# A change to a kernel

A Trainium2 kernel in Tile. Each change is traced through the code before it is run; then its result is given, and at the end why.

## The inputs

From the reference program:

~~~python
D_MODEL = 1024
BATCH = 1
SEQ = 512
DEPTH = 1
DEC_BATCH = 8
DEC_SEQ = 16
PAST_LEN = 256
CHUNK = 64
EPS = 1e-6
D_INNER = 2 * D_MODEL
SSD_HEAD_DIM = 64
SSD_HEADS = D_INNER // SSD_HEAD_DIM
SSD_GROUPS = 8
SSD_HPG = SSD_HEADS // SSD_GROUPS
SSD_STATE = 128
CONV_WIDTH = 4
CONV_DIM = D_INNER + 2 * SSD_GROUPS * SSD_STATE
SSD_NORM_GROUP = D_INNER // SSD_GROUPS
POOL_WINDOWS = (2, 4, 8, 16)
POOL_GROUPS = len(POOL_WINDOWS)
D_POOL = D_MODEL
POOL_GROUP_DIM = D_POOL // POOL_GROUPS
POOL_HIST = max(POOL_WINDOWS) - 1
D_FF = 4 * D_MODEL
N_BRANCH = 2
SPLIT_Z = D_INNER
SPLIT_XBC = SPLIT_Z + CONV_DIM
SPLIT_DT = SPLIT_XBC + SSD_HEADS
SPLIT_POOL = SPLIT_DT + D_POOL
D_IN_PROJ = SPLIT_POOL + N_BRANCH * D_MODEL
kernel_name = 'hybrid_ssd_pool_streaming_encoder_step'
~~~

The reference program's inputs, by name, type and shape:

~~~text
x_prompt: float32 [1, 512, 1024]
x_sample: float32 [8, 16, 1024]
state_ssm: float32 [1, 8, 32, 64, 128]
state_conv: float32 [1, 8, 3, 4096]
state_pool: float32 [1, 8, 15, 1024]
c_prompt: float32 [1, 1024]
c_sample: float32 [8, 1024]
w_ada: float32 [1, 1024, 6144]
b_ada: float32 [1, 6144]
g_pre_mix: float32 [1, 1024]
g_post_mix: float32 [1, 1024]
g_pre_mlp: float32 [1, 1024]
g_post_mlp: float32 [1, 1024]
w_in: float32 [1, 1024, 9248]
conv_w: float32 [1, 4, 4096]
conv_b: float32 [1, 4096]
dt_bias: float32 [1, 32]
a_log: float32 [1, 32]
d_skip: float32 [1, 32]
g_ssd_norm: float32 [1, 2048]
w_ssd_out: float32 [1, 2048, 1024]
w_pool_group: float32 [1, 4, 256, 256]
pool_scale: float32 [1, 1024]
w_o: float32 [1, 1024, 1024]
w_up: float32 [1, 1024, 4096]
w_down: float32 [1, 4096, 1024]
~~~

## The kernel

This version passes the check below. Parts that the changes do not touch are left out, as marked.

~~~python
from contextlib import ExitStack
import concourse.bass as bass
import concourse.tile as tile
from concourse import mybir
from concourse._compat import with_exitstack
F32 = mybir.dt.float32
F32R = mybir.dt.float32r
I32 = mybir.dt.int32
AF = mybir.ActivationFunctionType
ALU = mybir.AluOpType
PSUM = bass.MemoryType.PSUM
DRAM = bass.MemoryType.DRAM
D = 1024
DI = 2048
CD = 4096
NPROJ = 9248
DFF = 4096
EPS = 1e-6
NT = 5
TOK = 640
C_XBC = 2048
C_DT = 6144
C_POOL = 6176
C_GA = 7200
C_GB = 8224
CONST_PARTS = ("ident", "i4", "up", "us", "smp", "sms", "ones", "bm", "b4", "rc", "par")
def _const_layout():
    widths = dict(ident=128, i4=32, up=128, us=128, smp=128, sms=128, ones=128, bm=8, b4=4, rc=64, par=2)
    lay, o = {}, 0
    for n in CONST_PARTS:
        lay[n] = (o, o + widths[n])
        o += widths[n]
    return lay, o
CL, CW = _const_layout()
def _const_array():
# ... lines 36 to 40 left out
    parts = dict(
        ident=s == l, i4=(s % 32) == np.arange(32)[None, :], up=s <= l, us=(s <= l) & same, smp=s > l, sms=(s > l) & same,
        ones=np.ones((128, 128)), bm=(s // 16) == np.arange(8)[None, :],
        b4=((s // 16) % 4) == np.arange(4)[None, :], rc=np.broadcast_to(rc, (128, 64)),
        par=((s // 16) % 2) == np.arange(2)[None, :],
    )
# ... lines 47 to 54 left out
):
    nc = tc.nc
    V, S, T, G, Y = nc.vector, nc.scalar, nc.tensor, nc.gpsimd, nc.sync
    xin = [x_prompt[0, 128 * t:128 * (t + 1), :] for t in range(4)] + [x_sample.rearrange("b s d -> (b s) d")]
    yout = [y_prompt[0, 128 * t:128 * (t + 1), :] for t in range(4)] + [y_sample.rearrange("b s d -> (b s) d")]
    pp = ctx.enter_context(tc.tile_pool(name="persist", bufs=1))
    wp = ctx.enter_context(tc.tile_pool(name="weights", bufs=1))
    dp = ctx.enter_context(tc.tile_pool(name="scratch", bufs=1, space=DRAM))
    psb = ctx.enter_context(tc.tile_pool(name="psb", bufs=2, space=PSUM))
    pss = ctx.enter_context(tc.tile_pool(name="pss", bufs=4, space=PSUM))
    ident = pp.tile([128, 128], F32, name="ident")
    ada = pp.tile([128, 48, 9], F32, name="ada")
    cT = pp.tile([128, 8, 32], F32, name="cT")
    S1 = pp.tile([128, 8, 9], F32, name="S1")
    S2 = pp.tile([128, 8, 9], F32, name="S2")
    colf = pp.tile([128, 120], F32, name="colf")
    BADA, GPM, GPL, CB, GSN, PSC = 0, 48, 56, 64, 96, 112
    acs_d = dp.tile([5, 32, 128], F32, name="acs_d")
    dec_d = dp.tile([16, 2, 8], F32, name="dec_d")
    ms_d = dp.tile([8, 640], F32, name="ms_d")
    rs_d = dp.tile([8, 640], F32, name="rs_d")
    yg_d = dp.tile([16, 128, 640], F32, name="yg_d")
    ta_d = dp.tile([8, 128, 640], F32, name="ta_d")
    yp_d = dp.tile([8, 128, 640], F32, name="yp_d")
    bf_d = dp.tile([8, 128, 640], F32, name="bf_d")
    g_d = dp.tile([2, 9, 1024], F32, name="g_d")
    def bank(name):
        return pss.tile([128, 512], F32, tag="s", name=name)
    def big(name):
        return psb.tile([128, 1024], F32, tag="big", name=name)
    def raw(src, name, shape=None):
        r = wp.tile([128, 2048], F32, tag="raw", name=name, bufs=2)
        v = r if shape is None else r.rearrange(shape[0], **shape[1])
        if isinstance(src, (list, tuple)):
            for d, s in src:
                Y.dma_start(v[d], s)
        else:
            Y.dma_start(v, src)
        return v
    ring = {"n": 0, "extra": None}
    spare = {"slots": []}
    def split(src, shape, kw, first=True):
# ... lines 97 to 99 left out
        elif ring["extra"] is not None and ring["n"] % 5 == 3:
            h = ring["extra"].tile([128, 1024], F32R, tag="wxh", name="wxh", bufs=1).rearrange(shape, **kw)
            l = ring["extra"].tile([128, 1024], F32R, tag="wxl", name="wxl", bufs=1).rearrange(shape, **kw)
        else:
            h = wp.tile([128, 1024], F32R, tag="wh", name="wh", bufs=4).rearrange(shape, **kw)
            l = wp.tile([128, 1024], F32R, tag="wl", name="wl", bufs=4).rearrange(shape, **kw)
# ... lines 106 to 109 left out
    KF = ("p (k f) -> p k f", dict(k=8))
    def raw_cols(w, c0, name, n=256, k0=0):
        if n == 256:
            return raw(w[128 * k0:128 * k0 + 1024, c0:c0 + 256].rearrange("(k p) f -> p k f", p=128), name, KF)
        r = wp.tile([128, 2048], F32, tag="raw", name=name, bufs=2)
        v = r[:, :8 * n].rearrange("p (k f) -> p k f", k=8)
        Y.dma_start(v, w[128 * k0:128 * k0 + 1024, c0:c0 + n].rearrange("(k p) f -> p k f", p=128))
        return v
    def split_k(r3, i, first=True):
        return split(r3[:, :, 128 * i:128 * (i + 1)], *KF, first=first)
    PS0 = 256
    def reg(ps, g):
        return ps[:, 256:512] if g == 0 else ps[:, 512:896]
    def fmm(ps, w, act, ks, first, last, groups=(0, 1)):
        wh, wl = w
        (ah, al) = act
        n = len(ks)
        for i, (kw, ka) in enumerate(ks):
            for j, (ww, aa) in enumerate(((wh, ah), (wh, al), (wl, ah))):
                for g in groups:
                    T.matmul(reg(ps, g), ww[:, kw, :], aa[g][:, ka, :],
                             start=first and i == 0 and j == 0, stop=last and i == n - 1 and j == 2)
    def fmm_parts(parts, w, act, g):
        for k in range(8):
            for j, (ww, aa) in enumerate(((w[0], act[0]), (w[0], act[1]), (w[1], act[0]))):
                T.matmul(parts[g], ww[:, k, :], aa[g][:, k, :], start=k == 0 and j == 0, stop=k == 7 and j == 2)
    K8 = [(k, k) for k in range(8)]
    def tmp(tag, name):
        return pp.tile([128, 640], F32, tag=tag, name=name, bufs=2)
    def act_tiles(name):
        h = [pp.tile([128, 8, 256], F32R, tag="ah0", name=name + "h0"), pp.tile([128, 8, 384], F32R, tag="ah1", name=name + "h1")]
        l = [pp.tile([128, 8, 256], F32R, tag="al0", name=name + "l0"), pp.tile([128, 8, 384], F32R, tag="al1", name=name + "l1")]
        return h, l
    def tok_cols(a, t):
        return a[0][:, :, 128 * t:128 * (t + 1)] if t < 2 else a[1][:, :, 128 * (t - 2):128 * (t - 1)]
    def put(pair, k, src, tmp=None):
        h, l = pair
        for g, sl in ((0, slice(0, 256)), (1, slice(256, 640))):
            S.copy(h[g][:, k, :], src[:, sl])
            V.tensor_tensor(l[g][:, k, :], src[:, sl], h[g][:, k, :].bitcast(F32), ALU.subtract)
    def rsqrt(pool, m, shape, dst, tag):
        full = [40, 128] if tag[:2] == "nr" else shape
        y = pool.tile(full, F32, tag=tag[:2] + "y", name=tag + "y", bufs=1)[0:shape[0]]
        a = pool.tile(full, F32, tag=tag[:2] + "a", name=tag + "a", bufs=1)[0:shape[0]]
        V.tensor_scalar(y.bitcast(I32), m.bitcast(I32), 1, None, ALU.logical_shift_right)
        V.tensor_scalar(y.bitcast(I32), y.bitcast(I32), -1, 0x5F3759DF, ALU.mult, ALU.add)
        for it in range(3):
            V.tensor_tensor(a, y, y, ALU.mult)
            V.scalar_tensor_tensor(a, a, -0.5, m, ALU.mult, ALU.mult)
            V.scalar_tensor_tensor(dst if it == 2 else y, a, 1.5, y, ALU.add, ALU.mult)
    def rsqrt_col(pool, ssq, dst, tag, t):
        w = pool.tile([128, 8], F32, tag=tag, name=f"{tag}{t}", bufs=2)
# ... lines 162 to 175 left out
    cp = es_c.enter_context(tc.tile_pool(name="cssd", bufs=1))
    cst = cp.tile([128, CW], F32, name="cst")
    def K(n):
        return cst[:, CL[n][0]:CL[n][1]]
    colw = cp.tile([128, 128], F32, name="colw")
    dsk = cp.tile([128, 16], F32, name="dsk")
    scT = cp.tile([128, 32, 24], F32, name="scT")
    dts = cp.tile([128, NT, 32], F32, name="dts")
    dA = cp.tile([128, NT, 32], F32, name="dA")
    nacs = cp.tile([128, NT, 32], F32, name="nacs")
    dte = cp.tile([128, NT, 32], F32, name="dte")
    dcb = cp.tile([128, 4, 32], F32, name="dcb")
    dS = cp.tile([128, 16, 8], F32, name="dS")
    eo = cp.tile([128, 2, 32], F32, name="eo")
    bc32 = cp.tile([128, 3, 32], F32, name="bc32")
    es_p = ExitStack()
    pr = es_p.enter_context(tc.tile_pool(name="prologue", bufs=1))
    c9 = pr.tile([72, 128], F32, name="c9")
# ... lines 194 to 196 left out
    rowf = pr.tile([120, 128], F32, name="rowf")
    for o, a, n in ((BADA, b_ada, 48), (GPM, g_pre_mix, 8), (GPL, g_pre_mlp, 8), (CB, conv_b, 32), (GSN, g_ssd_norm, 16), (PSC, pool_scale, 8)):
        Y.dma_start(rowf[o:o + n, :], a.rearrange("o (n p) -> (o n) p", p=128))
    wdt = pr.tile([128, 8, 32], F32, name="wdt")
    Y.dma_start(wdt, w_in[0, :, C_DT:C_DT + 32].rearrange("(k p) f -> p k f", p=128))
    xt = []
    for t in range(NT):
        xx = pr.tile([128, 1024], F32, name=f"x{t}")
# ... lines 205 to 207 left out
    for b in range(4):
        ww = []
        for i in range(2):
            w = pr.tile([128, 8, 256], F32, tag="wada", name=f"wada0_{b}{i}", bufs=4) if b != 3 else None
            ww.append((w, w_ada[0, :, 1024 * i + 256 * b:1024 * i + 256 * (b + 1)].rearrange("(k p) f -> p k f", p=128)))
        ada_w.append(ww)
    roww = pr.tile([128, 128], F32, name="roww")
    for i, a in enumerate((dt_bias, a_log, d_skip)):
        G.dma_start(bc32[:, i, :], a[0].partition_broadcast(128))
    spr = pr.tile([120, 1024], F32, name="spr")
    G.dma_start(spr, state_pool.rearrange("o b k c -> (o b k) c"))
    ct = pr.tile([72, 128], F32, name="ct")
    S.activation(ct, c9, AF.Tanh, scale=0.5)
    V.scalar_tensor_tensor(ct, ct, 1.0, c9, ALU.add, ALU.mult)
    V.tensor_scalar(ct, ct, 0.5, None, ALU.mult)
# ... lines 223 to 233 left out
    def ada_steps(name, c0, n, pool, tag, gidx=None, gcols=0, g0=0):
        st = {}
        kr = 2048 // (4 * n)
        def step(k):
            if k == 0:
                st["ps"] = bank(f"ada{name}")
            if k % kr == 0:
                st["w"] = raw(w_ada[0, 128 * k:128 * (k + kr), c0:c0 + 4 * n].rearrange("(k p) f -> p k f", p=128), f"wada{name}_{k}",
                              ("p (k f) -> p k f", dict(k=kr)))
            if k == 0 and gidx is not None:
                st["bb"], st["bh"] = tmp("tA", f"bg{name}"), tmp("tB", f"bh{name}")
                for i in range(gcols // n):
# ... lines 246 to 248 left out
            for cg in range(4):
                T.matmul(st["ps"][32 * cg:32 * cg + 32, 0:n], cT[:, k, :], st["w"][:, k % kr, n * cg:n * (cg + 1)],
                         start=k == 0, stop=k == 7, tile_position=(0, 32 * cg))
        def fin():
            rows = st["rows"] = pool.tile([128, 640], F32, tag=tag, name=f"adarow{name}", bufs=2)[:, 0:n]
            S.copy(rows, st["ps"][:, 0:n])
            if gidx is not None:
                for i in range(gcols // n):
                    pr_ = slice(32 * (g0 + i), 32 * (g0 + i) + 9)
                    V.tensor_tensor(rows[pr_, :], rows[pr_, :], st["bb"][pr_, 0:n], ALU.add)
                    V.tensor_tensor(rows[pr_, :], rows[pr_, :], st["bh"][pr_, 0:n], ALU.mult)
                    G.dma_start(g_d[gidx, :, n * i:n * (i + 1)], rows[pr_, :])
        def fin2():
            rows = st["rows"]
            nj = n // 128
            pt = bank(f"adaT{name}")
            for j in range(nj):
                T.transpose(pt[:, 128 * j:128 * (j + 1)], rows[:, 128 * j:128 * (j + 1)], ident)
            sl = slice(c0 // 128, c0 // 128 + 4 * nj)
            V.tensor_tensor(
                ada[:, sl, :].rearrange("p (c j) r -> p c j r", j=nj),
                pt[:, 0:n].rearrange("p (j c r) -> p c j r", j=nj, r=32)[:, :, :, 0:9],
                colf[:, sl].rearrange("p (c j) -> p c j", j=nj).unsqueeze(3).broadcast_to([128, 4, nj, 9]), ALU.add)
        import functools
        return [functools.partial(step, k) for k in range(8)] + [fin, fin2]
    ssq = pr.tile([128, NT], F32, name="ssq")
    rst = pr.tile([128, NT], F32, name="rst")
    for t in range(NT):
        junk = pr.tile([128, 1024], mybir.dt.bfloat16, tag="junk", name=f"junk{t}", bufs=1)
        S.activation(junk, xt[t], AF.Square, accum_out=ssq[:, t:t + 1])
    V.tensor_scalar(ssq, ssq, 1.0 / D, EPS, ALU.mult, ALU.add)
    rsqrt(pr, ssq, [128, NT], rst, "n0")
    for t in range(NT):
        V.tensor_scalar(xt[t], xt[t], rst[:, t:t + 1], None, ALU.mult)
    POOL_ORDER = (0, 1, 2, 3)
    uh, ul = act_tiles("u")
    u = (uh, ul)
    spT = []
    for q in range(2):
        ps = bank(f"spT{q}")
        for i in range(4):
            c = 4 * q + i
            T.transpose(ps[:, 120 * i:120 * (i + 1)], spr[:, 128 * c:128 * (c + 1)], ident[0:120, 0:120])
        sp_ = tmp("tB", f"spT{q}")[:, 0:480]
        S.copy(sp_, ps[:, 0:480])
        spT.append(sp_.rearrange("p (i r) -> p i r", r=120))
    adap = {}
    def ada_load(b):
        for i, (w, src) in enumerate(ada_w[b]):
            if w is None:
                ada_w[b][i] = (raw(src, f"wada0_3{i}", KF), src)
            else:
                Y.dma_start(w, src)
    def ada_mm(b):
        ps = adap[b] = bank(f"ada0{b}")
        for k in range(8):
            for cg in range(4):
                T.matmul(ps[32 * cg:32 * cg + 32, 0:128], cT[:, k, :], ada_w[b][cg // 2][0][:, k, 128 * (cg % 2):128 * (cg % 2) + 128],
                         start=k == 0, stop=k == 7, tile_position=(0, 32 * cg))
        rows = adap[b, "r"] = pr.tile([128, 128], F32, tag="rows", name=f"rows{b}", bufs=2)
        S.copy(rows, ps[:, 0:128])
    def ada_cols(b):
        ps, rows = adap.pop(b), adap.pop((b, "r"))
        T.transpose(ps[:, 128:256], rows, ident)
        for i in range(2):
            sl = slice(8 * i + 2 * b, 8 * i + 2 * b + 2)
            V.tensor_tensor(ada[:, sl, :], ps[:, 128 + 64 * i:192 + 64 * i].rearrange("p (c r) -> p c r", r=32)[:, :, 0:9],
                            colf[:, sl].unsqueeze(2).broadcast_to([128, 2, 9]), ALU.add)
        kb = slice(2 * b, 2 * b + 2)
        V.scalar_tensor_tensor(S1[:, kb, :], ada[:, 8 + 2 * b:10 + 2 * b, :], 1.0,
                               colf[:, GPM + 2 * b:GPM + 2 * b + 2].unsqueeze(2).broadcast_to([128, 2, 9]), ALU.add, ALU.mult)
        uu = pr.tile([128, 2, 640], F32, tag="uu", name=f"uu{b}", bufs=1)
        for i in range(2):
            k = 2 * b + i
            V.tensor_scalar(uu[:, i, 0:512], xT[:, k, 0:512], S1[:, k, 0:1], ada[:, k, 0:1], ALU.mult, ALU.add)
        u4 = uu[:, :, 512:640].rearrange("p k (b s) -> p k b s", b=8)
        V.tensor_tensor(u4, xT[:, kb, 512:640].rearrange("p k (b s) -> p k b s", b=8),
                        S1[:, kb, 1:9].unsqueeze(3).broadcast_to([128, 2, 8, 16]), ALU.mult)
        V.tensor_tensor(u4, u4, ada[:, kb, 1:9].unsqueeze(3).broadcast_to([128, 2, 8, 16]), ALU.add)
        for g, sl in ((0, slice(0, 256)), (1, slice(256, 640))):
            S.copy(uh[g][:, kb, :], uu[:, :, sl])
            V.tensor_tensor(ul[g][:, kb, :], uu[:, :, sl], uh[g][:, kb, :].bitcast(F32), ALU.subtract)
    def dt_part(b, k):
        for j, aa in enumerate((uh, ul)):
            for t in range(4):
                T.matmul(dps[32 * t:32 * t + 32, 0:128], wdt[:, k, :], tok_cols(aa, t)[:, k, :].bitcast(F32),
                         start=k == 0 and j == 0, stop=k == 7 and j == 1, tile_position=(0, 32 * t))
            T.matmul(dps4[32 * b:32 * b + 32, 0:128], wdt[:, k, :], tok_cols(aa, 4)[:, k, :].bitcast(F32),
                     start=k == 2 * b and j == 0, stop=k == 2 * b + 1 and j == 1, tile_position=(0, 32 * b))
    ada_load(0)
    ada_load(1)
    r3 = raw_cols(w_in[0], C_POOL + 256 * POOL_ORDER[0], "wp_first")
    ada_mm(0)
    xT = pr.tile([128, 8, 640], F32, name="xT")
    for k in range(8):
# ... lines 344 to 359 left out
    S.copy(xT[:, 4:8, 512:640], ps.rearrange("p (k n) -> p k n", k=4))
    dps, dps4 = bank("dtp"), bank("dtp4")
    pps, pw = {}, {}
    for i in range(2):
# ... lines 364 to 383 left out
    dtT = tmp("tA", "dtT")
    S.copy(dtT[:, 0:128], dps[:, 0:128])
    S.copy(dtT[:, 128:256], dps4[:, 0:128])
    ps = bank("dtt")
    T.transpose(ps[:, 0:128], dtT[:, 0:128], ident)
    T.matmul(ps[:, 128:160], dtT[:, 128:256], K("i4"), start=True, stop=True)
    dx = cp.tile([128, NT, 32], F32, name="dx")
    V.tensor_tensor(dx, ps[:, 0:160].rearrange("p (t h) -> p t h", t=NT),
                    bc32[:, 0, :].unsqueeze(1).broadcast_to([128, NT, 32]), ALU.add)
    V.tensor_copy(dsk[0:64, :], bc32[0:64, 2, 0::2])
    V.tensor_copy(dsk[64:128, :], bc32[64:128, 2, 1::2])
    Y.dma_start(cst[:, 160:CW], consts[:, 160:CW])
    es_p.close()
    es_p = ExitStack()
    pr = es_p.enter_context(tc.tile_pool(name="pooling", bufs=1))
    e = pr.tile([128, NT, 32], F32, name="spe")
    S.activation(e, dx, AF.Abs)
    S.activation(e, e, AF.Exp, scale=-1.0)
    q = pr.tile([128, NT, 32], F32, name="spq")
    s2 = pr.tile([128, NT, 32], F32, name="sps")
# ... lines 404 to 413 left out
    ea = pr.tile([128, 32], F32, name="ea")
    S.activation(ea, bc32[:, 1, :], AF.Exp)
    V.scalar_tensor_tensor(dA, dts, -1.0, ea.unsqueeze(1).broadcast_to([128, NT, 32]), ALU.mult, ALU.mult)
    dAp, dAs = dA[:, 0:4, :], dA[:, 4, :]
    def csum(name, mp, ms):
        ps = bank(name)
        T.matmul(ps[:, 0:128], K(mp), dAp, start=True, stop=True)
        T.matmul(ps[:, 128:160], K(ms), dAs, start=True, stop=True)
        return ps[:, 0:160].rearrange("p (t h) -> p t h", t=NT)
    def dt_sums():
        acs_ps = csum("acs", "up", "us")
        S.activation(nacs, acs_ps, AF.Copy, scale=-1.0)
        es = pr.tile([128, 32], F32, name="es")
        S.activation(es, acs_ps[:, 4, :], AF.Exp)
        V.tensor_tensor(eo, es.unsqueeze(1).broadcast_to([128, 2, 32]), K("par").unsqueeze(2).broadcast_to([128, 2, 32]), ALU.mult)
        S.activation(dte, csum("dte", "smp", "sms"), AF.Exp)
        ps = bank("tot")
        T.matmul(ps[:, 0:128], K("ones"), dAp, start=True, stop=True)
        S.activation(dcb, ps[:, 0:128].rearrange("p (t h) -> p t h", t=4), AF.Exp)
        acsT = pr.tile([32, 640], F32, name="acsT")
        psa, psc = bank("acsTa"), bank("acsTb")
        for t in range(4):
            T.matmul(psa[0:32, 128 * t:128 * (t + 1)], dA[:, t, :], K("up"), start=True, stop=True)
        T.matmul(psc[0:32, 0:128], dAs, K("us"), start=True, stop=True)
        T.matmul(psc[0:32, 128:136], dAs, K("bm"), start=True, stop=True)
        S.copy(acsT[:, 0:512], psa[0:32, :])
        S.copy(acsT[:, 512:640], psc[0:32, 0:128])
        decr = pr.tile([32, 8], F32, name="decr")
        S.activation(decr, psc[0:32, 128:136], AF.Exp)
        G.dma_start(acs_d.rearrange("t h l -> h t l"), acsT.rearrange("h (t l) -> h t l", t=NT))
        G.dma_start(dec_d.rearrange("q j b -> (q j) b"), decr)
        for j in range(2):
            G.dma_start(dS[64 * j:64 * (j + 1)], dec_d[:, j, :].partition_broadcast(64))
    wpl = pr.tile([128, 2048], F32, name="wpl")
    wplv = wpl.rearrange("p (g k f) -> p g k f", g=4, k=2)
    Y.dma_start(wplv, w_pool_group[0].rearrange("g (k p) f -> p g k f", p=128))
    npo = pr.tile([120, 1024], F32, name="npo")
    npp = pr.tile([15, 1024], F32, name="npp")
    pms = {}
    def p_post(ft):
        gi, i = divmod(ft, 2)
        w = (2, 4, 8, 16)[gi]
        if i == 0:
            pms[gi] = tuple([pr.tile([128, 2, n], F32R, tag=f"pm{c}{z}", name=f"pm{c}{z}_{gi}", bufs=2) for z, n in enumerate((256, 384))] for c in "hl")
        ps = pps.pop(ft)
        pv = ps[:, PS0:PS0 + 640].rearrange("p (b s) -> p b s", s=16)
        pb = pr.tile([128, 40, 31], F32, tag="pb", name=f"pb{ft}", bufs=2)
# ... lines 461 to 465 left out
        while step < w:
            lo2 = 15 - (w - 2 * step)
            nx = pr.tile([128, 40, 31], F32, tag="ps", name=f"psum{ft}_{step}", bufs=2)
            V.tensor_tensor(nx[:, :, lo2:31], cur[:, :, lo2:31], cur[:, :, lo2 - step:31 - step], ALU.add)
            cur, step = nx, 2 * step
        pm = pr.tile([128, 640], F32, tag="pm", name=f"pm{ft}", bufs=2)
# ... lines 472 to 478 left out
    def np_out():
        ft, pb = pending.pop(0)
        pt = bank(f"npT{ft}")
        T.transpose(pt[0:15, 0:128], pb[:, 31, 16:31], ident)
        pbc = pr.tile([128, 120], F32, tag="pbc", name=f"pbc{ft}", bufs=2)
        V.tensor_copy(pbc.rearrange("p (b s) -> p b s", b=8), pb[:, 32:40, 16:31])
        T.transpose(pt[0:120, 128:256], pbc, ident)
        S.copy(npp[:, 128 * ft:128 * (ft + 1)], pt[0:15, 0:128])
        S.copy(npo[:, 128 * ft:128 * (ft + 1)], pt[0:120, 128:256])
    def p_pair(gi):
        r3 = raw_cols(w_in[0], C_POOL + 256 * gi, f"wp{gi}")
        for i in range(2):
            pps[2 * gi + i] = big(f"pp{2 * gi + i}")
            fmm(pps[2 * gi + i], split_k(r3, i, gi != POOL_ORDER[1]), u, K8, True, True)
            np_out()
            p_post(2 * gi + i)
    def ypool(gi):
        h = wp.tile([128, 1024], F32R, tag="wh", name="wh", bufs=4)[:, 0:512].rearrange("p (k f) -> p k f", k=2)
        l = wp.tile([128, 1024], F32R, tag="wl", name="wl", bufs=4)[:, 0:512].rearrange("p (k f) -> p k f", k=2)
        S.copy(h, wplv[:, gi])
        V.tensor_tensor(l, wplv[:, gi], h.bitcast(F32), ALU.subtract)
        for i in range(2):
            ft = 2 * gi + i
            ps = big(f"ypp{ft}")
            fmm(ps, (h[:, :, 128 * i:128 * (i + 1)], l[:, :, 128 * i:128 * (i + 1)]), pms[gi], [(0, 0), (1, 1)], True, True)
            yp = pr.tile([128, 640], F32, tag="yp", name=f"yp{ft}", bufs=2)
            S.activation(yp, ps[:, PS0:PS0 + 640], AF.Identity, scale=colf[:, PSC + ft:PSC + ft + 1])
            G.dma_start(yp_d[ft], yp)
    gst = {}
    def gate(which, f):
# ... lines 509 to 512 left out
        th = tmp("tA", f"tg{which}{f}")
        S.activation(th, ps[:, PS0:PS0 + 640], AF.Tanh, scale=0.5)
        if which == "a":
            G.dma_start(ta_d[f], th)
        else:
# ... lines 518 to 520 left out
            G.dma_start(bf_d[f], yp)
    gate_list = [lambda w=w, f=f: gate(w, f) for w in "ab" for f in range(8)]
    for i in range(2):
        p_post(2 * POOL_ORDER[0] + i)
# ... lines 525 to 528 left out
    for q in range(4):
        scr = pr.tile([24, 1024], F32, tag="scr", name=f"scr{q}", bufs=2)
# ... lines 531 to 546 left out
    A = es_a.enter_context(tc.tile_pool(name="phaseA", bufs=1))
    xcs, szs = {}, {}
    def conv_tile(ps, dst, ci, rc, slot):
        pv = ps[:, PS0:PS0 + 640].rearrange("p (b s) -> p b s", s=16)
        rw = A.tile([128, 40, 19], F32, tag="rw", name=f"rw{ci}", bufs=2)
# ... lines 552 to 555 left out
        ac = A.tile([128, 640], F32, tag="ac", name=f"ac{ci}", bufs=2)
        a3 = ac.rearrange("p (b s) -> p b s", s=16)
        S.activation(ac, ps[:, PS0:PS0 + 640], AF.Identity, bias=colf[:, CB + ci:CB + ci + 1], scale=colw[:, 96 + ci:97 + ci])
        for k in range(3):
            V.scalar_tensor_tensor(a3, rw[:, :, k:k + 16], colw[:, 32 * k + ci:32 * k + ci + 1], a3, ALU.mult, ALU.add)
        th = A.tile([128, 640], F32, tag="th", name=f"th{ci}", bufs=2)
# ... lines 562 to 564 left out
    def proj(g):
        st = {}
        cols = (2 * g, 2 * g + 1, 16 + g, 24 + g)
        def xtile(i):
            if i == 0:
                st["xc"] = xcs[g] = A.tile([128, 4, 640], F32, tag="xc", name=f"xc{g}", bufs=2)
                st["rc"] = A.tile([128, 4, 27], F32, tag="rc", name=f"rcc{g}", bufs=2)
                st["r"] = raw_cols(w_in[0], C_XBC + 256 * g, f"wxs{g}")
            if i == 2:
                st["r"] = raw([((slice(None), slice(None), slice(128 * j, 128 * (j + 1))),
                                w_in[0, :, C_XBC + 2048 + 1024 * j + 128 * g:C_XBC + 2048 + 1024 * j + 128 * (g + 1)].rearrange("(k p) f -> p k f", p=128))
                               for j in range(2)], f"wbc{g}", KF)
            ps = big(f"px{g}_{i}")
            fmm(ps, split_k(st["r"], i % 2), u, K8, True, True)
            conv_tile(ps, st["xc"][:, i, :], cols[i], st["rc"], i)
        def conv_out():
            pt = bank(f"ncT{g}")
            T.transpose(pt[0:108, 0:128], st["rc"].rearrange("p a b -> p (a b)"), ident)
            nct = A.tile([108, 128], F32, tag="nct", name=f"nct{g}", bufs=1)
            S.copy(nct, pt[0:108, 0:128])
            for i, c in enumerate(cols):
                G.dma_start(conv_prompt[0, 0, :, 128 * c:128 * (c + 1)], nct[27 * i:27 * i + 3, :])
                G.dma_start(conv_sample[0].rearrange("b k c -> (b k) c")[:, 128 * c:128 * (c + 1)], nct[27 * i + 3:27 * (i + 1), :])
        def ztile(i):
            if i == 0:
                st["sz"] = szs[g] = A.tile([128, 2, 640], F32, tag="sz", name=f"sz{g}", bufs=2)
                st["r"] = raw_cols(w_in[0], 256 * g, f"wz{g}")
            ps = big(f"pz{g}_{i}")
            fmm(ps, split_k(st["r"], i), u, K8, True, True)
            th = A.tile([128, 640], F32, tag="th", name=f"tz{g}_{i}", bufs=2)
            S.activation(th, ps[:, PS0:PS0 + 640], AF.Tanh, scale=0.5)
            V.scalar_tensor_tensor(st["sz"][:, i, :], th, 1.0, ps[:, PS0:PS0 + 640], ALU.add, ALU.mult)
            if i == 1:
                conv_out()
        return [lambda i=i: xtile(i) for i in range(4)] + [lambda i=i: ztile(i) for i in range(2)]
    later = []
    def ssd(g):
        st = {}
        hs = slice(4 * g, 4 * g + 4)
        def common(t):
            xc = st["xc"]
            n = f"{g}_{t}"
            ts = slice(128 * t, 128 * (t + 1))
            ab = A.tile([128, 4, 128], F32, tag="ab", name="ab" + n, bufs=3)
            Y.dma_start(ab, acs_d[t, hs, :].partition_broadcast(128))
            tp = bank("tp" + n)
            for i in range(3):
                T.transpose(tp[:, 128 * i:128 * (i + 1)], xc[:, i, ts], ident)
            T.matmul(tp[:, 384:512], xc[:, 2, ts], xc[:, 3, ts], start=True, stop=True)
            xr = A.tile([128, 4, 64], F32, tag="xr", name="xr" + n, bufs=2)
            xrd = A.tile([128, 4, 64], F32, tag="xrd", name="xrd" + n, bufs=2)
            bt = A.tile([128, 128], F32, tag="bt", name="bt" + n, bufs=2)
            V.tensor_tensor(xr, tp[:, 0:256].rearrange("p (h d) -> p h d", h=4),
                            dts[:, t, hs].unsqueeze(2).broadcast_to([128, 4, 64]), ALU.mult)
            S.copy(bt, tp[:, 256:384])
            cb = A.tile([128, 128], F32, tag="cb", name="cb" + n, bufs=2)
            V.tensor_tensor(cb, tp[:, 384:512], K("us" if t == 4 else "up"), ALU.mult)
            V.tensor_tensor(xrd, xr, dte[:, t, hs].unsqueeze(2).broadcast_to([128, 4, 64]), ALU.mult)
            M = A.tile([128, 4, 128], F32, tag="M", name="M" + n, bufs=2)
            for hh in range(4):
                V.tensor_scalar(M[:, hh, :], ab[:, hh, :], nacs[:, t, 4 * g + hh:4 * g + hh + 1], 0.0, ALU.add, ALU.min)
            S.activation(M, M, AF.Exp)
            V.tensor_tensor(M, M, cb.unsqueeze(1).broadcast_to([128, 4, 128]), ALU.mult)
            if 0 < t < 4:
                S.activation(ab, ab, AF.Exp)
                V.tensor_tensor(ab, ab, xc[:, 3, ts].unsqueeze(1).broadcast_to([128, 4, 128]), ALU.mult)
            return xc, n, ts, ab, xr, xrd, bt, M
        def skip(qq, ts, py):
            V.scalar_tensor_tensor(st["yb"][:, qq, ts], st["xc"][:, qq, ts], dsk[:, 2 * g + qq:2 * g + qq + 1],
                                   py[:, 128 * qq:128 * (qq + 1)], ALU.mult, ALU.add)
        def diag(py, qq, xr, M, stop):
            for j in range(2):
                T.matmul(py[64 * j:64 * (j + 1), 128 * qq:128 * (qq + 1)], xr[:, 2 * qq + j, :], M[:, 2 * qq + j, :],
                         start=True, stop=stop)
        def prep(t):
            st[t] = common(t)
        def prompt(t):
            xc, n, ts, ab, xr, xrd, bt, M = st.pop(t)
            hprev = st.get("h")
            py = bank("py" + n)
            for qq in range(2):
                diag(py, qq, xr, M, t == 0)
                if t:
                    for j in range(2):
                        hx = 2 * qq + j
                        T.matmul(py[64 * j:64 * (j + 1), 128 * qq:128 * (qq + 1)], hprev[:, 64 * hx:64 * (hx + 1)], ab[:, hx, :],
                                 start=False, stop=True)
            for qq in range(2):
                skip(qq, ts, py)
            sp = bank("sp" + n)
            T.matmul(sp[:, 0:256], bt, xrd, start=True, stop=True)
            hn = A.tile([128, 256], F32, tag="hn", name="hn" + n, bufs=2)
            if t == 0:
                S.copy(hn, sp[:, 0:256])
            else:
                V.tensor_tensor(hn.rearrange("p (h d) -> p h d", h=4), hprev.rearrange("p (h d) -> p h d", h=4),
                                dcb[:, t, hs].unsqueeze(2).broadcast_to([128, 4, 64]), ALU.mult)
                V.tensor_tensor(hn, hn, sp[:, 0:256], ALU.add)
            st["h"] = hn
            if t == 3:
# ... lines 665 to 667 left out
                hf = A.tile([128, 2, 128], F32, tag="hf", name="hf" + n, bufs=1)
                S.copy(hf, pt[:, 0:256].rearrange("p (q n) -> p q n", q=2))
                G.dma_start(ssm_prompt[0, 0, hs, :, :].rearrange("(q h) p n -> (h p) q n", q=2), hf)
        def start():
            st["xc"], st["sz"] = xcs.pop(g), szs.pop(g)
            st["yb"] = A.tile([128, 2, 640], F32, tag="yb", name=f"yb{g}", bufs=1)
            st["h0"] = []
            for qq in range(2):
                h0 = A.tile([128, 8, 128], F32, tag="h0", name=f"h0{g}_{qq}", bufs=2)
                Y.dma_start(h0, state_ssm[0, :, 4 * g + 2 * qq:4 * g + 2 * qq + 2, :, :].rearrange("b h p n -> (h p) b n"))
                st["h0"].append(h0)
        def sample_t():
            st["yo"] = po = bank(f"yo{g}")
            for qq in range(2):
                hT = A.tile([128, 8, 128], F32, tag="hT", name=f"hT{g}_{qq}", bufs=1)
# ... lines 683 to 687 left out
                for par in range(2):
                    for c in range(4):
                        o = 256 * par + 128 * qq
                        T.matmul(po[32 * c:32 * c + 32, o:o + 128], st["xc"][:, 3, 512 + 32 * c:512 + 32 * c + 32],
                                 hT[:, 2 * c + par, :], start=True, stop=True, tile_position=(0, 32 * c))
            st["yos"] = yo = A.tile([128, 640], F32, tag="th", name=f"yos{g}", bufs=2)[:, 0:512]
            V.tensor_tensor(yo.rearrange("p (e h d) -> p e h d", e=2, h=4), po.rearrange("p (e h d) -> p e h d", e=2, h=4),
                            eo[:, :, hs].unsqueeze(3).broadcast_to([128, 2, 4, 64]), ALU.mult)
            V.tensor_tensor(yo[:, 0:256], yo[:, 0:256], yo[:, 256:512], ALU.add)
        def sample_a():
            xc, n, ts, ab, xr, xrd, bt, M = st["s"] = st.pop(4)
            yo = st["yos"]
            py = bank("py" + n)
            for qq in range(2):
                diag(py, qq, xr, M, True)
                T.matmul(py[:, 128 * qq:128 * (qq + 1)], yo[:, 128 * qq:128 * (qq + 1)], ident, start=False, stop=True, skip_group_check=True)
                skip(qq, ts, py)
        def sample_b():
            xc, n, ts, ab, xr, xrd, bt, M = st["s"]
            hl = A.tile([128, 8, 128], F32, tag="hT", name=f"hl{n}", bufs=1).rearrange("p b n -> p (b n)").bitcast(F32R)
            xh, xl, bh, bl = hl[:, 0:256], hl[:, 256:512], hl[:, 512:640], hl[:, 640:768]
            x2 = xrd.rearrange("p h d -> p (h d)")
            S.copy(bh, bt)
            S.copy(xh, x2)
            V.tensor_tensor(bl, bt, bh.bitcast(F32), ALU.subtract)
            V.tensor_tensor(xl, x2, xh.bitcast(F32), ALU.subtract)
            bm = A.tile([128, 2, 4, 128], F32R, tag="bm", name="bm" + n, bufs=1)
            for c, z in enumerate((bh, bl)):
                for b in range(4):
                    S.activation(bm[:, c, b, :], z.bitcast(F32), AF.Copy, scale=K("b4")[:, b:b + 1])
            for qq in range(2):
                h0 = st["h0"][qq]
                sps = [bank(f"ss{n}_{qq}{hb}") for hb in range(2)]
                for hb, sp in enumerate(sps):
                    rows = slice(64 * hb, 64 * (hb + 1))
                    for j, (xx, c) in enumerate(((xh, 0), (xh, 1), (xl, 0))):
                        T.matmul(sp, xx[rows, 128 * qq:128 * (qq + 1)], bm[rows, c, :, :], start=j == 0, stop=j == 2, tile_position=(64 * hb, 0))
                for hb, sp in enumerate(sps):
                    for b in range(4):
                        V.scalar_tensor_tensor(h0[:, 4 * hb + b, :], h0[:, 4 * hb + b, :], dS[:, 2 * g + qq, 4 * hb + b:4 * hb + b + 1],
                                               sp[:, 128 * b:128 * (b + 1)], ALU.mult, ALU.add)
                G.dma_start(ssm_sample[0, :, 4 * g + 2 * qq:4 * g + 2 * qq + 2, :, :].rearrange("b h p n -> (h p) b n"), h0)
        def finish():
            yb, sz = st["yb"], st["sz"]
            for i in range(2):
                V.tensor_tensor(sz[:, i, :], yb[:, i, :], sz[:, i, :], ALU.mult)
            G.dma_start(yg_d[2 * g:2 * g + 2].rearrange("i p n -> p i n"), sz)
            q0 = A.tile([128, 640], F32, tag="th", name=f"sq{g}", bufs=2)
            q1 = A.tile([128, 640], F32, tag="th", name=f"sr{g}", bufs=2)
            S.activation(q0, sz[:, 0, :], AF.Square)
            S.activation(q1, sz[:, 1, :], AF.Square)
            V.tensor_tensor(q0, q0, q1, ALU.add)
            later.append((g, q0))
        def finish2():
            g, q0 = later.pop(0)
            pm_ = bank(f"ms{g}")
            for c in range(4):
                T.matmul(pm_[32 * c:32 * c + 32, 0:160], K("ones")[:, 0:32], q0[:, 160 * c:160 * (c + 1)], start=True, stop=True,
                         tile_position=(0, 32 * c))
            msr = A.tile([128, 160], F32, tag="msr", name=f"msr{g}", bufs=1)
            S.copy(msr, pm_[:, 0:160])
            Y.dma_start(ms_d[g].rearrange("(c n) -> c n", c=4), msr[0:128:32, :])
        def seq(*fs):
            return lambda: [f() for f in fs]
        P = lambda t: (lambda: prompt(t))
        R = lambda t: (lambda: prep(t))
        return [seq(start, R(0)), seq(P(0), R(1)), seq(P(1), R(2)), seq(P(2), R(3)), seq(P(3), R(4), sample_t),
                sample_a, sample_b, finish, finish2]
    def rstd(i, g0, g1):
        n = 5 * (g1 - g0)
        msr = cp.tile([40, 128], F32, tag="msall", name=f"msall{i}", bufs=1)[0:n, :]
        rsr = cp.tile([40, 128], F32, tag="rsall", name=f"rsall{i}", bufs=1)[0:n, :]
        Y.dma_start(msr, ms_d[g0:g1].rearrange("g (t l) -> (g t) l", t=NT))
        V.tensor_scalar(msr, msr, 1.0 / 1024, EPS, ALU.mult, ALU.add)
        rsqrt(cp, msr, [n, 128], rsr, f"nr{i}")
        Y.dma_start(rs_d[g0:g1].rearrange("g (t l) -> (g t) l", t=NT), rsr)
    def merge(main, side):
        n, m = len(main), len(side)
        j = 0
        for i, f in enumerate(main):
            f()
            while j < m and (j + 1) * n <= (i + 1) * m:
                side[j]()
                j += 1
        while j < m:
            side[j]()
            j += 1
# ... lines 775 to 778 left out
    AD = {2: a1[:5], 3: a1[5:], 4: a2[:5], 5: a2[5:]}
    for g in range(1, 8):
# ... lines 781 to 784 left out
        merge(main, side)
    V.scalar_tensor_tensor(S2, ada[:, 32:40, :], 1.0, colf[:, GPL:GPL + 8].unsqueeze(2).broadcast_to([128, 8, 9]), ALU.add, ALU.mult)
    rstd(0, 0, 7)
    merge(gate_list[:6], ssd(7))
# ... lines 789 to 794 left out
    B = es_b.enter_context(tc.tile_pool(name="phaseB", bufs=1))
    ynh, ynl = [], []
    for g in range(8):
        rb = B.tile([128, 640], F32, tag="rb", name=f"rb{g}", bufs=3)
        Y.dma_start(rb, rs_d[g].partition_broadcast(128))
        hh = [B.tile([128, 2, 256], F32R, name=f"ynh0_{g}"), B.tile([128, 2, 384], F32R, name=f"ynh1_{g}")]
        ll = [B.tile([128, 2, 256], F32R, name=f"ynl0_{g}"), B.tile([128, 2, 384], F32R, name=f"ynl1_{g}")]
        for i in range(2):
            yg = B.tile([128, 640], F32, tag="yg", name=f"yg{g}_{i}", bufs=4)
            Y.dma_start(yg, yg_d[2 * g + i])
            V.scalar_tensor_tensor(yg, yg, colf[:, GSN + 2 * g + i:GSN + 2 * g + i + 1], rb, ALU.mult, ALU.mult)
            put((hh, ll), i, yg)
        ynh.append(hh)
        ynl.append(ll)
    mh, ml = act_tiles("m")
# ... lines 810 to 828 left out
    E = ctx.enter_context(tc.tile_pool(name="phaseC", bufs=1))
    def load_g(i, name):
        gp = E.tile([128, 1024], F32, tag="gp", name=name + "p", bufs=1)
        gs = E.tile([128, 1024], F32, tag="gs", name=name + "s", bufs=1)
        Y.dma_start(gp, g_d[i, 0].partition_broadcast(128))
        for b in range(8):
            Y.dma_start(gs[16 * b:16 * (b + 1), :], g_d[i, 1 + b].partition_broadcast(16))
        return gp, gs
    def tmm(ps, act, t, ws, ka, cols, first, last):
        ah, al = tok_cols(act[0], t), tok_cols(act[1], t)
        n = len(ws)
        for i, (wh, wl) in enumerate(ws):
            k = ka + i
            for j, (aa, ww) in enumerate(((ah, wh), (ah, wl), (al, wh))):
                T.matmul(ps, aa[:, k, :], ww[:, cols], start=first and i == 0 and j == 0, stop=last and i == n - 1 and j == 2)
    def rms(ssq, t, tag):
        r = E.tile([128, 1], F32, tag=tag + "r", name=f"{tag}r{t}", bufs=2)
        rsqrt_col(E, ssq, r, tag, t)
        return r
    x1 = [E.tile([128, 1024], F32, name=f"x1_{t}") for t in range(NT)]
    sq = E.tile([128, NT, 4], F32, name="sqs")
    HELD = {}
    es_o = ExitStack()
    O = es_o.enter_context(tc.tile_pool(name="wo", bufs=1))
    ws = []
    for kk in range(4):
        r = raw(w_o[0, 256 * kk:256 * (kk + 1), :].rearrange("(k p) f -> p k f", p=128), f"wo{kk}", ("p (k f) -> p k f", dict(k=2)))
        for i in range(2):
            if len(ws) < 2:
                ws.append(split(r[:, i, :], "p f -> p f", {}))
            else:
                h = O.tile([128, 1024], F32R, name=f"woh{kk}{i}")
                l = O.tile([128, 1024], F32R, name=f"wol{kk}{i}")
# ... lines 862 to 866 left out
    T_ORDER = (4, 2, 3, 0, 1)
# ... lines 868 to 871 left out
    HC = [slice(0, 512), slice(512, 1024)]
    def wo_tile(t):
        ps = big(f"po{t}")
        ah, al = tok_cols(mh, t), tok_cols(ml, t)
        a = O.tile([128, 1024], F32, tag="xh", name=f"ag{t}", bufs=3)
        def mm(half, k):
            for j, (aa, ww) in enumerate(((ah, ws[k][0]), (ah, ws[k][1]), (al, ws[k][0]))):
                T.matmul(ps[:, HC[half]], aa[:, k, :], ww[:, HC[half]], start=k == 0 and j == 0, stop=k == 7 and j == 2)
        order = [(h, k) for k in range(8) for h in range(2)] if t == 4 else [(h, k) for h in range(2) for k in range(8)]
        for h, k in order:
            mm(h, k)
        for half, hc in enumerate(HC):
            jk = O.tile([128, 512], mybir.dt.bfloat16, tag="jk", name=f"jk{t}{half}", bufs=2)
# ... lines 885 to 887 left out
        for half, hc in enumerate(HC):
            V.scalar_tensor_tensor(x1[t][:, hc], a[:, hc], r1, x1[t][:, hc], ALU.mult, ALU.add)
            jk = O.tile([128, 512], mybir.dt.bfloat16, tag="jk", name=f"jl{t}{half}", bufs=2)
            S.activation(jk, x1[t][:, hc], AF.Square, accum_out=sq[:, t, 2 + half:3 + half])
        r2 = rms(sq[:, t, 2:4], t, "rb")
        V.tensor_scalar(a[:, HC[0]], x1[t][:, HC[0]], r2, None, ALU.mult)
        S.activation(a[:, HC[1]], x1[t][:, HC[1]], AF.Copy, scale=r2)
        return a
    def make_v(t, a):
        vht, vlt = tok_cols(vh, t), tok_cols(vl, t)
        for kq in range(2):
            ks = slice(4 * kq, 4 * kq + 4)
# ... lines 900 to 902 left out
            vv = O.tile([128, 512], F32, tag="vv", name=f"vv{t}{kq}", bufs=2)
            v3 = vv.rearrange("p (k n) -> p k n", k=4)
            if t < 4:
                for k in range(4):
                    kk = 4 * kq + k
                    sl = slice(128 * k, 128 * (k + 1))
                    if kq:
                        S.activation(vv[:, sl], pt[:, sl], AF.Identity, bias=ada[:, 24 + kk, 0:1], scale=S2[:, kk, 0:1])
                    else:
                        V.tensor_scalar(vv[:, sl], pt[:, sl], S2[:, kk, 0:1], ada[:, 24 + kk, 0:1], ALU.mult, ALU.add)
            else:
                v4 = vv.rearrange("p (k b s) -> p k b s", k=4, b=8)
                V.tensor_tensor(v4, pt.rearrange("p (k b s) -> p k b s", k=4, b=8), S2[:, ks, 1:9].unsqueeze(3).broadcast_to([128, 4, 8, 16]), ALU.mult)
                V.tensor_tensor(v4, v4, ada[:, 24 + 4 * kq:28 + 4 * kq, 1:9].unsqueeze(3).broadcast_to([128, 4, 8, 16]), ALU.add)
            S.copy(vht[:, ks, :], v3)
            V.tensor_tensor(vlt[:, ks, :], v3, vht[:, ks, :].bitcast(F32), ALU.subtract)
# ... lines 919 to 926 left out
    def up_first(i, r):
        w = split_k(r, i % 2, i < 3)
        if i < 2:
            ps = big(f"pu0{i}")
            parts = [reg(ps, 0), reg(ps, 1)]
        else:
            if i == 2:
                shared.append(bank("pu0g0"))
            parts = [shared[0][:, 256 * (i - 2):256 * (i - 1)], bank(f"pu0{i}g1")[:, 0:384]]
        first.append((parts, w))
        fmm_parts(parts, w, (vh, vl), 1)
# ... lines 938 to 948 left out
    F = ctx.enter_context(tc.tile_pool(name="mlp", bufs=1))
    g2 = load_g(1, "g2")
    acc = [F.tile([128, 1024], F32, name=f"acc{t}") for t in range(NT)]
    hid = {}
    def up(e):
        hh = [F.tile([128, 4, 256], F32R, tag="hh0", name=f"hh0_{e}", bufs=2), F.tile([128, 4, 384], F32R, tag="hh1", name=f"hh1_{e}", bufs=2)]
        ll = [F.tile([128, 4, 256], F32R, tag="hl0", name=f"hl0_{e}", bufs=2), F.tile([128, 4, 384], F32R, tag="hl1", name=f"hl1_{e}", bufs=2)]
        for fp in range(2):
            for i in range(2):
                k = 2 * fp + i
                if e and i == 0:
                    r3 = raw_cols(w_up[0], 512 * e + 256 * fp, f"wu{e}{fp}")
                rl = F.tile([128, 640], F32, tag="rl", name=f"rl{e}{k}", bufs=2)
# ... lines 962 to 969 left out
                V.tensor_tensor(rl, rl, rl, ALU.mult)
                put((hh, ll), k, rl)
        hid[e] = (hh, ll)
    def w_rows(e, slots):
        ws = []
        for kk in range(2):
            r = raw(w_down[0, 512 * e + 256 * kk:512 * e + 256 * (kk + 1), :].rearrange("(k p) f -> p k f", p=128), f"wd{e}{kk}",
                    ("p (k f) -> p k f", dict(k=2)))
            for i in range(2):
                if slots:
                    spare["slots"] = [slots.pop(0)]
                ws.append(split(r[:, i, :], "p f -> p f", {}))
        return ws
    def down(es):
        acts = [hid.pop(e) for e in es]
        if len(es) == 2:
            tags = [t for g, n in ((0, 2), (1, 3)) for t in [(f"ah{g}", f"al{g}", n)]]
            slots = []
            for th_, tl_, n in tags:
                m = 2048 * n // 2
                bh = pp.tile([128, 8, 256 if n == 2 else 384], F32R, tag=th_, name="wv" + th_).rearrange("p a b -> p (a b)")
                bl = pp.tile([128, 8, 256 if n == 2 else 384], F32R, tag=tl_, name="wv" + tl_).rearrange("p a b -> p (a b)")
                slots += [(bh[:, 1024 * i:1024 * (i + 1)], bl[:, 1024 * i:1024 * (i + 1)]) for i in range(n)]
        else:
            slots = []
        ws = [w_rows(e, slots if i else []) for i, e in enumerate(es)]
        last = es[-1] == 7
        for t in range(NT):
            cuts = (0, 512, 768, 1024) if last and t == NT - 1 else (0, 512, 1024)
            parts = [slice(a, b) for a, b in zip(cuts, cuts[1:])]
            ag = []
            for i, hc in enumerate(parts):
# ... lines 1002 to 1008 left out
                if last:
                    jk = F.tile([128, 512], mybir.dt.bfloat16, tag="jk", name=f"jf{i}{t}", bufs=2)
                    S.activation(jk[:, 0:hc.stop - hc.start], acc[t][:, hc], AF.Square, accum_out=sq[:, t, i:i + 1])
                    if i < 2:
                        ag.append(tmp("tAtB"[2 * i:2 * i + 2], f"agf{t}{i}"))
                    if len(parts) == 3 and i == 1:
                        V.tensor_tensor(sq[:, t, 1:2], sq[:, t, 0:1], sq[:, t, 1:2], ALU.add)
                    o = 512 if i else 0
# ... lines 1017 to 1028 left out
_INS = ['x_prompt', 'x_sample', 'state_ssm', 'state_conv', 'state_pool', 'c_prompt', 'c_sample',
        'w_ada', 'b_ada', 'g_pre_mix', 'g_post_mix', 'g_pre_mlp', 'g_post_mlp', 'w_in', 'conv_w', 'conv_b',
        'dt_bias', 'a_log', 'd_skip', 'g_ssd_norm', 'w_ssd_out', 'w_pool_group', 'pool_scale', 'w_o', 'w_up', 'w_down']
_OUTS = [(1, 512, 1024), (8, 16, 1024), (1, 1, 32, 64, 128), (1, 1, 3, 4096), (1, 1, 15, 1024),
         (1, 8, 32, 64, 128), (1, 8, 3, 4096), (1, 8, 15, 1024)]
def kernel(**inputs):
# ... lines 1035 to 1042 left out
    for name, a in given:
        arrays[f"in_{name}_dram"] = a
        args.append(nc.dram_tensor(f"in_{name}_dram", a.shape, _mybir.dt.from_np(a.dtype), kind="ExternalInput").ap())
    for i, shape in enumerate(_OUTS):
        args.append(nc.dram_tensor(f"out_{i}_dram", shape, F32, kind="ExternalOutput").ap())
# ... lines 1048 to 1052 left out
~~~

## The check

Each version is built for the chip and then run in the instruction-level simulator with its race detector on. The run must end, and the outputs must be finite and agree with the reference within bounds. A version can fail by a data race, a semaphore race, a deadlock, NaN or inf, wrong values, a read of memory that it has not written, or a refusal by the build. The simulator fills memory that was never written with NaN and refuses most reads of bytes that still belong to an earlier tile. Tile gives a tile its slot at its first write; tiles of one tag take their slots in the order in which the code first writes them, while other ready work may be reordered; a deadlock over slots is found when the kernel is built.

## Change 1, to the kernel above

~~~diff
--- before.py
+++ after.py
@@ -292,7 +292,7 @@
         sp_ = tmp("tB", f"spT{q}")[:, 0:480]
         S.copy(sp_, ps[:, 0:480])
         spT.append(sp_.rearrange("p (i r) -> p i r", r=120))
-    adap = {}
+    adap, uus = {}, {}
     def ada_load(b):
         for i, (w, src) in enumerate(ada_w[b]):
             if w is None:
@@ -317,7 +317,7 @@
         kb = slice(2 * b, 2 * b + 2)
         V.scalar_tensor_tensor(S1[:, kb, :], ada[:, 8 + 2 * b:10 + 2 * b, :], 1.0,
                                colf[:, GPM + 2 * b:GPM + 2 * b + 2].unsqueeze(2).broadcast_to([128, 2, 9]), ALU.add, ALU.mult)
-        uu = pr.tile([128, 2, 640], F32, tag="uu", name=f"uu{b}", bufs=1)
+        uu = uus[b] = pr.tile([128, 2, 640], F32, tag="uu", name=f"uu{b}", bufs=1)
         for i in range(2):
             k = 2 * b + i
             V.tensor_scalar(uu[:, i, 0:512], xT[:, k, 0:512], S1[:, k, 0:1], ada[:, k, 0:1], ALU.mult, ALU.add)
@@ -329,12 +329,12 @@
             S.copy(uh[g][:, kb, :], uu[:, :, sl])
             V.tensor_tensor(ul[g][:, kb, :], uu[:, :, sl], uh[g][:, kb, :].bitcast(F32), ALU.subtract)
     def dt_part(b, k):
-        for j, aa in enumerate((uh, ul)):
-            for t in range(4):
-                T.matmul(dps[32 * t:32 * t + 32, 0:128], wdt[:, k, :], tok_cols(aa, t)[:, k, :].bitcast(F32),
-                         start=k == 0 and j == 0, stop=k == 7 and j == 1, tile_position=(0, 32 * t))
-            T.matmul(dps4[32 * b:32 * b + 32, 0:128], wdt[:, k, :], tok_cols(aa, 4)[:, k, :].bitcast(F32),
-                     start=k == 2 * b and j == 0, stop=k == 2 * b + 1 and j == 1, tile_position=(0, 32 * b))
+        uu = uus[b]
+        for t in range(4):
+            T.matmul(dps[32 * t:32 * t + 32, 0:128], wdt[:, k, :], uu[:, k - 2 * b, 128 * t:128 * (t + 1)],
+                     start=k == 0, stop=k == 7, tile_position=(0, 32 * t))
+        T.matmul(dps4[32 * b:32 * b + 32, 0:128], wdt[:, k, :], uu[:, k - 2 * b, 512:640],
+                 start=k == 2 * b, stop=k == 2 * b + 1, tile_position=(0, 32 * b))
     ada_load(0)
     ada_load(1)
     r3 = raw_cols(w_in[0], C_POOL + 256 * POOL_ORDER[0], "wp_first")
@@ -622,16 +622,15 @@
             V.tensor_tensor(xrd, xr, dte[:, t, hs].unsqueeze(2).broadcast_to([128, 4, 64]), ALU.mult)
             M = A.tile([128, 4, 128], F32, tag="M", name="M" + n, bufs=2)
             for hh in range(4):
-                V.tensor_scalar(M[:, hh, :], ab[:, hh, :], nacs[:, t, 4 * g + hh:4 * g + hh + 1], 0.0, ALU.add, ALU.min)
-            S.activation(M, M, AF.Exp)
-            V.tensor_tensor(M, M, cb.unsqueeze(1).broadcast_to([128, 4, 128]), ALU.mult)
+                S.activation(M[:, hh, :], ab[:, hh, :], AF.Exp, bias=nacs[:, t, 4 * g + hh:4 * g + hh + 1])
+            V.scalar_tensor_tensor(M, M, 1.0, cb.unsqueeze(1).broadcast_to([128, 4, 128]), ALU.min, ALU.mult)
             if 0 < t < 4:
                 S.activation(ab, ab, AF.Exp)
                 V.tensor_tensor(ab, ab, xc[:, 3, ts].unsqueeze(1).broadcast_to([128, 4, 128]), ALU.mult)
             return xc, n, ts, ab, xr, xrd, bt, M
-        def skip(qq, ts, py):
-            V.scalar_tensor_tensor(st["yb"][:, qq, ts], st["xc"][:, qq, ts], dsk[:, 2 * g + qq:2 * g + qq + 1],
-                                   py[:, 128 * qq:128 * (qq + 1)], ALU.mult, ALU.add)
+        def skip(ts, py):
+            yt = st["yb"][:, :, ts]
+            V.tensor_tensor(yt, yt, py[:, 0:256].rearrange("p (q n) -> p q n", q=2), ALU.add)
         def diag(py, qq, xr, M, stop):
             for j in range(2):
                 T.matmul(py[64 * j:64 * (j + 1), 128 * qq:128 * (qq + 1)], xr[:, 2 * qq + j, :], M[:, 2 * qq + j, :],
@@ -649,8 +648,7 @@
                         hx = 2 * qq + j
                         T.matmul(py[64 * j:64 * (j + 1), 128 * qq:128 * (qq + 1)], hprev[:, 64 * hx:64 * (hx + 1)], ab[:, hx, :],
                                  start=False, stop=True)
-            for qq in range(2):
-                skip(qq, ts, py)
+            skip(ts, py)
             sp = bank("sp" + n)
             T.matmul(sp[:, 0:256], bt, xrd, start=True, stop=True)
             hn = A.tile([128, 256], F32, tag="hn", name="hn" + n, bufs=2)
@@ -671,6 +669,8 @@
         def start():
             st["xc"], st["sz"] = xcs.pop(g), szs.pop(g)
             st["yb"] = A.tile([128, 2, 640], F32, tag="yb", name=f"yb{g}", bufs=1)
+            for qq in range(2):
+                S.activation(st["yb"][:, qq, :], st["xc"][:, qq, :], AF.Copy, scale=dsk[:, 2 * g + qq:2 * g + qq + 1])
             st["h0"] = []
             for qq in range(2):
                 h0 = A.tile([128, 8, 128], F32, tag="h0", name=f"h0{g}_{qq}", bufs=2)
@@ -701,7 +701,7 @@
             for qq in range(2):
                 diag(py, qq, xr, M, True)
                 T.matmul(py[:, 128 * qq:128 * (qq + 1)], yo[:, 128 * qq:128 * (qq + 1)], ident, start=False, stop=True, skip_group_check=True)
-                skip(qq, ts, py)
+            skip(ts, py)
         def sample_b():
             xc, n, ts, ab, xr, xrd, bt, M = st["s"]
             hl = A.tile([128, 8, 128], F32, tag="hT", name=f"hl{n}", bufs=1).rearrange("p b n -> p (b n)").bitcast(F32R)
~~~

### Trace

1. The hunks in order.
 - `adap, uus = {}, {}`: a second Python dict, no memory.
 - `uu = uus[b] = pr.tile(...)`: the tile (tag "uu", bufs=1, [128, 2, 640] F32) is kept by name for a later reader.
 - `dt_part`: the moving operand changes from `uh` plus `ul` to `uu[:, k - 2 * b, ...]`; the j loop goes. PSUM outputs are `dps` and `dps4`, with new start/stop terms.
 - `common`: four VectorE add/min instructions become four ScalarE Exp with pointer bias; the separate Exp goes; min with 1.0 is joined to the mask product. Touches `M`, `ab`, `nacs`, `cb`.
 - `skip`: becomes one add over both halves, in place on `yb`, with `py[:, 0:256]`.
 - `prompt` and `sample_a`: `skip` is called once, after the qq loop.
 - `start`: two ScalarE copies scaled by `dsk` seed `yb`.

2. `dt_part` indices. The old stop term `k == 2 * b + 1` and start term `k == 2 * b` for `dps4` show that block b owns k = 2b and 2b+1. So `k - 2 * b` is 0 or 1: b=0 gives k 0,1; b=2 gives k 4,5; b=3 gives k 6,7. `uu` is built with `k = 2 * b + i`, so index i matches. Columns 128t for t 0..3 give 0:512 and the sample uses 512:640; `tok_cols` covers the same tokens. Both operands are [128, 32] and [128, 128] F32, as the bitcast ones were.

3. `dt_part` accumulation. Each quadrant 32t of `dps` gets eight matmuls, the first with start at k=0 and the last with stop at k=7. Quadrant 32b of `dps4` gets two, start at 2b and stop at 2b+1. The Trainium skill states that a starting matmul clears written-bits over the whole bank but only in the quadrants it writes, so four groups in four quadrants do not disturb each other. Numerically, `ul` is `uu` minus `uh`, so the two-term sum stood for the direct product with `uu`.

4. Does `uu` survive until `dt_part` reads it? The tag has one slot. `uu1` gets it at its first write, the `V.tensor_scalar(uu[:, i, 0:512], ...)` of `ada_cols(1)`, after every accessor of `uu0`, now including ten matmuls. The calls to `dt_part` stand in left-out lines, so their place relative to `ada_cols(b + 1)` cannot be read.
 If they come before it, the release is plain. If they come after, `uu1` must still wait for them. What do they need? `wdt`, `uu0`, and the slots of `dps` and `dps4`. None of these operands is produced from `uu1`; the accumulation order in `dps` puts block 0 ahead of block 1. Other ready work may be reordered, so no cycle is shown by the printed lines, though that late-call case remains a risk. Each `uus[b]` key is filled in `ada_cols(b)`, and the old code needed `uh` of block b from the same function, so the name exists.

5. The pool `pr` is closed by `es_p.close()` after `dtT` copies `dps` and `dps4`. All `dt_part` calls therefore precede the close, and the closure's `uus` is never used in the "pooling" pool.

6. `M` in `common`, t=1, g=0, hh=0. `S.activation(M[:, hh, :], ab[:, hh, :], AF.Exp, bias=nacs[...])` gives exp(acs_l − acs_s). The Trainium skill gives the activation as func(scale·in + bias) with a per-partition bias, so the operand is legal: `nacs[:, t, 4 * g + hh:4 * g + hh + 1]` is [128, 1]. For l ≥ s the sum is not positive apart from rounding, exp ≤ about 1, and min 1.0 matches the old min 0. For l < s the old code clamped to 0 before Exp; the new one does not.

7. How large can the unclamped argument be? `dA` is −dts·exp(a_log), negative; `nacs` is minus its running sum down to 128 rows. At s=127, l=0 the argument is the sum of 127 terms of dt·exp(a_log). Overflow in fp32 begins near 88.7, a mean term of about 0.70. The draws of `a_log`, `dt_bias` and `w_in` are not printed, so neither side can be fixed. If it overflows, `M` holds +inf before `V.scalar_tensor_tensor(M, M, 1.0, cb..., ALU.min, ALU.mult)`.
 Then inf min 1.0 is 1.0, and `cb` there is a zero from the `K("up")` mask, so the product is 0, not NaN. The outputs stay finite; only an intermediate could be inf. For t=4 the masked entries mix separate 16-token sums, whose arguments are at most one such sum.

8. In-place operands of that instruction: `M` is [128, 4, 128], `cb` broadcast to the same; input and output share the same element positions. The later `S.activation(ab, ab, AF.Exp)` overwrites `ab` after the four Exp reads on the same engine, and Tile tracks that write-after-read. VectorE no longer reads `ab` before it, so that wait simply moves.

9. `yb` in `start`. `AF.Copy` with a pointer scale is already used in `sample_b`. `dsk` is written for rows 0:64 and 64:128 over 16 columns; column 2g+qq reaches 15 at g=7, in range. `xc[:, 0:2, :]` was written by `conv_tile`, whose end is partly left out, but `common` reads the same planes for tp. `yb` has bufs=1; the first write moves from `skip` in `prompt(0)` to `start`. The previous reader is `finish` of group g−1, eighth in its nine-item list; `start` opens the next group's list. `finish2` does not touch `yb`, so its deferral is harmless here. The group loop's driving lines are left out in part.

10. `skip` over five tiles: ts runs 0:128 through 512:640, so each `yb` column is seeded once and added once. `st["yb"][:, :, ts]` is [128, 2, 128] and `py` rearranged is the same. One PSUM input, which the Trainium skill allows on VectorE, with an SBUF output. The sum x·d + y is unchanged.

11. PSUM in `sample_a`. For qq=0 the two diag matmuls start on partitions 0:64 and 64:128, then the `yo` matmul adds over columns 0:128. The qq=1 diag starts clear bits in the same quadrants but not data, and no further matmul touches columns 0:128. Columns 128:256 are set by that diag before their `yo` add. Reading after both is safe, and the read removed between halves only took a wait from TensorE. In `prompt` t=1 the qq=0 history adds also finish before the qq=1 start.

12. `finish` still multiplies `yb` by `sz` after the last add, ordered by Tile. No tile was added, so no space question arises.

13. Weighing. No printed line gives a certain fault. The riskiest new access is the late read of `uu`, held by its one-slot release waiting for all readers; the riskiest value is Exp without the clamp, closed for outputs by `ALU.min` with 1.0 and the zero in `cb`, open only for an inf flagged on the way. A pass is forecast, with inf as the main alternative and slot deadlock behind it.

Verdict before the run: it passes the check (chance of passing: 66 in 100).

### Result

The version produced NaN or inf.

~~~text
NonfiniteError: dt.float32@ab0_0_2023_set+128:[[512, 128], [1, 128]]_acted has 277 nonfinite elements, 1.690673828125%
~~~

## Trying a fix

Step 7 found this. `ab0_0` is `ab` at g=0, t=0; offset 128 with `[1, 128]` is hh=1, and `acted` is its Exp. 277 of 128·128 results, 1.69%, are nonfinite before `ALU.min`. A repair must clamp the argument before Exp, keeping the bias adds on ScalarE.

~~~diff
--- before.py
+++ after.py
@@ -623,5 +623,7 @@
             M = A.tile([128, 4, 128], F32, tag="M", name="M" + n, bufs=2)
             for hh in range(4):
-                S.activation(M[:, hh, :], ab[:, hh, :], AF.Exp, bias=nacs[:, t, 4 * g + hh:4 * g + hh + 1])
+                S.activation(M[:, hh, :], ab[:, hh, :], AF.Identity, bias=nacs[:, t, 4 * g + hh:4 * g + hh + 1])
+            V.tensor_scalar(M, M, 0.0, None, ALU.min)
+            S.activation(M, M, AF.Exp)
             V.scalar_tensor_tensor(M, M, 1.0, cb.unsqueeze(1).broadcast_to([128, 4, 128]), ALU.min, ALU.mult)
             if 0 < t < 4:
~~~

Identity leaves the finite sum of `ab` and `nacs`, the clamp makes it at most 0, and Exp then stays near or below 1, so no inf can arise. The later min with 1.0 is harmless. No tile is added; `M` passes between the two engines in place, ordered by Tile. What remains is a second fault hidden behind this stop, in the seeded `yb` or in `sample_a`; their printed accesses look sound, so a pass is likely. Chance of passing: 86 in 100.

The patched version passed the check.

The run confirms that clamping ahead of Exp cures the fault; the patched version was not run on a chip. The adds stay on ScalarE, but the patch gives up the add folded into Exp: a whole-tile VectorE min and a separate ScalarE Exp return. The later min with 1.0 now does next to nothing and could go. The run tested these lines together with the other hunks, so it singles out none of those.

## Why change 1 failed

The check inspects the result of each activation, not just the outputs; this rule comes from the message. A min that follows Exp therefore comes too late. In the kernel before the change, `0.0, ALU.add, ALU.min` held every argument at or below 0 ahead of Exp, the masked entries with l < s included.

On a chip, likely only the checker objects: `min` with 1.0 gives 1.0, and `cb` is zero there through `K("up")`. The Trainium skill gives Exp of +Inf as +Inf; the argument here is large but finite, and this was not run.

The trace in hindsight. Step 7 reached the place and let it go. It found the clamp gone, put the overflow at a mean term of about 0.70 (88.7 / 127, correct), then wrote "The outputs stay finite; only an intermediate could be inf". The stated check lists "NaN or inf" as a failure and does not limit it to the outputs, so that sentence named a possible failure rather than closing one. Step 13 did leave "an inf flagged on the way" open and named inf as the main alternative, but still forecast a pass on "closed for outputs by `ALU.min`".

It also treated the size of the arguments as an even question. The old clamp directly ahead of `AF.Exp` and up to 127 same-signed terms were signs that pointed towards overflow, although the draws are not printed and the code alone could not settle it.

The slot risk in step 4 did not materialise: the patched version leaves `dt_part` and the one-slot `uu` as the change made them and passes. The index and PSUM counts of steps 2, 3, 10 and 11 hold.

To carry over. When a clamp moves from before an Exp to after it, bound the argument over the masked entries too. A later min and a zero mask keep the product finite but not the Exp's own result, which this check inspects.
